# A change to a kernel

A Trainium2 kernel in raw Bass. Each change is traced through the code before it is run; then its result is given, and at the end why.

## The inputs

From the reference program:

~~~python
D_MODEL = 2048
BATCH = 1
SEQ = 256
DEPTH = 1
GRID_W = 64
D_MIX = D_MODEL
NH_A = 4
DH_A = D_MIX // 2 // NH_A
W_A = NH_A * DH_A
NH_B = 8
DH_B = (D_MIX - W_A) // NH_B
W_B = NH_B * DH_B
CHUNK = 64
WIN_ROWS_MAX = 8
WIN_COLS = 16
D_FF = ((8 * D_MODEL // 3 + 255) // 256) * 256
CONV_W = 3
N_MOD = 6
N_GATES = 4 * NH_A
IN_SIZES = (W_A, W_A, W_A, W_A, N_GATES, W_B, W_B, W_B)
IN_COLS = sum(IN_SIZES)
IN_SPLITS = tuple(int(s) for s in np.cumsum(IN_SIZES)[:-1])
EPS = 1e-6
DEPTH_2 = 2
N_MIXERS = 2
N_A = (DEPTH_2 + N_MIXERS - 1) // N_MIXERS
N_B = DEPTH_2 // N_MIXERS
NORM_EPS = 1e-6
SGU_BLOCK = 128
SGU_WIDTH = 2 * D_MODEL
SGU_GROUPS = 16
SGU_GROUP_DIM = SGU_WIDTH // SGU_GROUPS
MLA_HEADS = 16
Q_LORA_RANK = 448
KV_LORA_RANK = 512
QK_NOPE_DIM = 128
QK_ROPE_DIM = 64
V_HEAD_DIM = 128
MLA_WIDTH = MLA_HEADS * V_HEAD_DIM
ROPE_THETA = 10000.0
Q_BLOCK = 128
_drawn_inputs = setup_inputs
def setup_inputs(seed=0):
    out = dict(first_inputs(seed))
    for name, value in second_inputs(seed + 1).items():
        if name != "x":
            out[name + "_2"] = value
    return out
def setup_inputs(seed=0):
    import zlib
    import numpy as np
    out = dict(_drawn_inputs(seed))
    spreads = {}
    factors = {'g_norm1': 8.0,
     'g_head_a': 8.0,
     'rpb': 8.0,
     'g_norm2': 8.0,
     'conv_b': 8.0,
     'ada_b_2': 3.246,
     'post_g_2': 2.752,
     'sgu_norm_g_2': 6.012,
     'sgu_b_s_2': 5.077,
     'mla_q_norm_g_2': 8.0,
     'mla_kv_norm_g_2': 3.817}
    for name, (base, spread) in spreads.items():
        noise = np.random.default_rng([zlib.crc32(name.encode()), seed]).standard_normal(out[name].shape)
        drawn = base * np.exp(spread * noise) if base else spread * noise
        out[name] = __import__('jax').numpy.asarray(drawn.astype(out[name].dtype))
    for name, factor in factors.items():
        out[name] = (out[name] * factor).astype(out[name].dtype)
    return out
~~~

## The kernel

This version passes the check below. Parts that the changes do not touch are left out, as marked.

~~~python
from contextlib import ExitStack
import concourse.bass as bass
import numpy as np
from concourse import mybir
F32 = mybir.dt.float32
F32R = mybir.dt.float32r
ALU = mybir.AluOpType
ACT = mybir.ActivationFunctionType
AX = mybir.AxisListType
P = 128
D = 2048
KC = D // P
T = 256
TT = T // P
WCOLS = 512
PIECE = 2048
SLOTS = 4
HSLOTS = 3
AHEAD = 2
ASLOTS = 4
# ... lines 21 to 23 left out
NH_A, DH_A = 4, 256
NH_B, DH_B = 8, 128
GRID_W, WIN_COLS = 64, 16
# ... lines 27 to 32 left out
MH, NOPE, ROPE, VD = 16, 128, 64, 128
QR, KVR = 448, 512
HEADW = NOPE + 2 * ROPE + NOPE
SCALE_A = DH_A ** -0.5
# ... lines 37 to 43 stand in the diff
TOKENS = {"va": 2, "vb": 2, "sgu_v": 8, "sgu_out": 4, "mla_v": 4, "mla_out": 4}
PARTS = {"mla_v": 1, "sgu_out": 8}
HALVED = ["ka", "qa", "qb", "kb", "oa", "w_up0", "w_up1", "sgu_u", "sgu_z", "lat", "mla_z"]
W_IN = ["ka", "qa", "va", "qb", "kb", "vb", "oa"]
STAGES = W_IN + ["w_out", "w_up0", "w_down0", "w_up1", "w_down1", "sgu_v", "sgu_u", "sgu_z", "sgu_out", "lat", "mla_z",
# ... lines 49 to 62 left out
TOTAL = _q
STAGE_OF = [(n, j) for n in STAGES for j in range(NPIECES[n])]
SH1, SC1, GA1, SH2, SC2, GA2, S0, C0, G0, S1, C1, G1 = range(12)
UNITS = 4
UCOLS = D // UNITS
# ... lines 68 to 73 stand in the diff
ADA_AT, _p = {}, FIRST_UNITS * APIECES
for _s, _j, _slots, _n in ADA_SPANS:
# ... lines 76 to 79 left out
assert _p == 12 * UNITS * APIECES
FOLDS = [(GA1, 1), (SH2, 2), (GA2, 1), (S0, 2), (G0, 1), (S1, 2), (G1, 1)]
FOLD_UNITS = 12
BLOCK = 32
# ... lines 84 to 90 stand in the diff
PAIRS = KC // 2
NORMS = ["norm2", "final"]
ADDED = {n: (PAIRS - 1) * (i + 1) for i, n in enumerate(NORMS)}
SQUARED = {n: PAIRS * (i + 1) for i, n in enumerate(NORMS)}
# ... lines 95 to 104 left out
class Chain:
    def __init__(self, eng, sem):
        self.eng, self.sem, self.count = eng, sem, 0
    def link(self, ins):
        ins.then_inc(self.sem, 1)
        self.count += 1
        self.eng.wait_ge(self.sem, self.count)
def build(nc, a):
    with ExitStack() as ctx:
        base = (nc.sbuf_base + 63) // 64 * 64
        cursor = [0]
        def at_(name, shape, offset, dt=F32):
            assert base + 4 * (offset + int(np.prod(shape[1:]))) <= nc.sbuf_usable_end, name
            return nc.alloc_sbuf_tensor_at(name, shape, dt, offset=base + 4 * offset)
        def sb(name, shape, dt=F32):
# ... lines 120 to 122 left out
        def sem(name):
            return ctx.enter_context(nc.semaphore(name))
# ... lines 125 to 129 left out
        w_lo = at_("w_lo", [P, SLOTS, PIECE], o_raw, F32R)
        w_hi = sb("w_hi", [P, HSLOTS, PIECE], F32R)
        ada = sb("ada", [P, ASLOTS, APIECE])
        acc = sb("acc", [P, UCOLS])
        fold = sb("fold", [P, FOLD_UNITS, UCOLS // BLOCK])
        sel = sb("sel", [P, 2 * P - BLOCK])
        par = sb("par", [P, NPAR])
        mods = sb("mods", [P, 12 * KC])
        csil = sb("csil", [P, 2, KC])
        gain = sb("gain", [P, 5, KC])
        ident = sb("ident", [P, P])
        ones = sb("ones", [P, P])
        rstd = sb("rstd", [P, T])
# ... lines 143 to 146 left out
        nt = sb("nt", [P, 4, T])
        stat = sb("stat", [P, 2, 32])
        small_b = sb("small_b", [P, 2, 4, 2])
        small_m = sb("small_m", [P, 4, 4, 2])
        o_work = cursor[0]
# ... lines 152 to 161 stand in the diff
        an = qa
        va = work("va", [P, TT, 1024], 4096)
        mask_a = work("mask_a", [P, 2, 512], 6144)
# ... lines 165 to 178 left out
        wmask = at_("wmask", [P, GRID_W], o_ssq + 80)
# ... lines 180 to 219 left out
        pm = [ctx.enter_context(nc.psum_tensor(f"pm{b}", [P, 512], F32)) for b in range(2)]
        px = [ctx.enter_context(nc.psum_tensor(f"px{b}", [P, 512], F32)) for b in range(4)]
        pv = ctx.enter_context(nc.psum_tensor("pv", [P, 512], F32))
        ps = ctx.enter_context(nc.psum_tensor("ps", [P, 512], F32))
        ring = [pm[0], pm[1], ps]
# ... lines 225 to 227 left out
        ident_in = sem("ident_in")
        mask_in = sem("mask_in")
        x_in = sem("x_in")
        mix_const_in = sem("mix_const_in")
        wmask_in = sem("wmask_in")
        bias_in = sem("bias_in")
        mla_const_in = sem("mla_const_in")
        hi_ready = sem("hi_ready")
# ... lines 236 to 242 stand in the diff
        fold_summed = sem("fold_summed")
        fold_taken = sem("fold_taken")
        silu_c = sem("silu_c")
# ... lines 246 to 257 left out
        xn_ready = sem("xn_ready")
        hh_ready = sem("hh_ready")
        h_ready = sem("h_ready")
# ... lines 261 to 263 left out
        gw_hi_ready = sem("gw_hi_ready")
        gw_lo_ready = sem("gw_lo_ready")
        gate_ps = sem("gate_ps")
        gate_rows = sem("gate_rows")
# ... lines 268 to 344 left out
        ada_full = [sem(f"ada_full{s}") for s in range(2 * ASLOTS)]
# ... lines 346 to 349 left out
        def flat(ap):
            return ap.rearrange("p a b -> p (a b)")
        def pcol(name, c, rows=slice(0, P)):
            c = c + PCOL[name]
            return par[rows, c:c + 1] if isinstance(c, int) else par[rows, bass.ds(c, 1)]
        def pcols(name, n, c=0):
            return par[:, PCOL[name] + c:PCOL[name] + c + n]
        def mod(v, c):
            c = c + v * KC
            return mods[:, c:c + 1] if isinstance(c, int) else mods[:, bass.ds(c, 1)]
        def over(ap, n):
            return ap.unsqueeze(1).to_broadcast([ap.shape[0], n, ap.shape[1]])
        def halves(ap, n=2):
            return ap.rearrange("p (a b) -> p a b", a=n)
        def whole(ap):
            return ap.bitcast(F32)
        def both(ap):
            return lambda c: (ap[:, c, :], ap[:, c, 0:T])
# ... lines 368 to 377 left out
        def halved(stage, c):
            return HBASE[stage] + c + 1
# ... lines 380 to 407 stand in the diff
            sp.wait_ge(out_done, PAIRS * 16)
        @block.tensor
        def _(pe):
            def fold_group(n):
                v, count = FOLDS[n]
                if n == 0:
                    pe.wait_ge(sel_in, 16)
# ... lines 415 to 421 stand in the diff
                    lo = P - BLOCK - BLOCK * j
                    mm = pe.matmul(pv[:, 0:count * KC], sel[:, lo:lo + P], src[:, :, j], start=(j == 0), stop=(j == 3))
                mm.then_inc(fold_summed, 1)
            def columns(stage, c, src, need=None, late=None, order=None):
                n = UBASE[stage] + c
                dst, kc, parts = ring[n % 3], 0, COLUMNS[stage][1]
                if n >= 3:
                    pe.wait_ge(bank_free[n % 3], n // 3)
                for part in range(parts):
                    q = piece(stage, c * parts + part)
                    count = elems(q) // P
                    if late is not None:
                        late()
                    pe.wait_ge(lo_ready, q + 1)
                    wh, wl = (halves(w[:, s, 0:count * P], count) for w, s in ((w_hi, q % HSLOTS), (w_lo, q % SLOTS)))
                    for n_, k in enumerate(order or range(count)):
                        if need is not None and kc % 4 == 0:
                            need(kc // 4)
                        hl, hi = src(kc - n_ + k)
                        last = part == parts - 1 and n_ == count - 1
                        pe.matmul(dst[:, :], wh[:, k, :], hl, start=(kc == 0), stop=False, skip_group_check=True)
                        mm = pe.matmul(dst[:, 0:T], wl[:, k, :], hi, start=False, stop=last, skip_group_check=True)
                        kc += 1
                    mm.then_inc(piece_done, 1)
            def column_pair(stage, src, need):
# ... lines 447 to 450 left out
                for kc in range(KC):
                    need(kc)
                    hl, hi = src(kc)
                    for c in range(2):
                        dst = ring[(n + c) % 3]
                        wh, wl = (halves(w[:, s, :], KC) for w, s in ((w_hi, (q + c) % HSLOTS), (w_lo, (q + c) % SLOTS)))
# ... lines 457 to 460 left out
            def tokens(stage, blk, need=None, after=None, src=h):
                n, parts = UBASE[stage] + TT * blk, PARTS.get(stage, 4)
                for part in range(parts):
                    q = piece(stage, parts * blk + part)
                    pe.wait_ge(lo_ready, q + 1)
                    wh, wl = (halves(w[:, s, :], 4) for w, s in ((w_hi, q % HSLOTS), (w_lo, q % SLOTS)))
                    for tt in range(TT):
# ... lines 468 to 470 left out
                        for k in range(4):
# ... lines 472 to 474 left out
                            h_hi, h_lo = src[:, kc, tt * P:(tt + 1) * P], src[:, kc, T + tt * P:T + (tt + 1) * P]
                            pe.matmul(dst[:, :], h_hi, wh[:, k, :], start=(kc == 0), stop=False, skip_group_check=True)
                            pe.matmul(dst[:, :], h_hi, wl[:, k, :], start=False, stop=False, skip_group_check=True)
                            mm = pe.matmul(dst[:, :], h_lo, wh[:, k, :], start=False, stop=(kc == 4 * parts - 1), skip_group_check=True)
                        if part == parts - 1 and tt == 0:
                            mm.then_inc(tokens_0, 1)
# ... lines 481 to 494 stand in the diff
                    pe.wait_ge(sqg_added, PAIRS - 1)
                else:
# ... lines 497 to 508 left out
            def h_needed(norm):
                return lambda kc: pe.wait_ge(h_ready, H_NORMS.index(norm) * KC + kc + 1)
            def stage_columns(stage, need=None):
                if need is not None:
                    column_pair(stage, both(h), need)
# ... lines 514 to 539 stand in the diff
                    for free, n in last_freed("qa"):
# ... lines 541 to 621 left out
            for part in W_IN:
                if part in TOKENS:
                    for blk in range(TOKENS[part]):
# ... lines 625 to 631 stand in the diff
                        order=[*range(8, KC), *range(8)] if c == 0 else None)
# ... lines 633 to 766 left out
            def scores(hn):
                j = hn % HBANKS
                A = bank_a[j]
# ... lines 770 to 835 left out
        def _(act):
            chain = Chain(act, act_step)
            def split(q):
                if q >= HSLOTS:
                    act.wait_ge(piece_done, q - HSLOTS + 1)
                n = elems(q)
# ... lines 842 to 848 stand in the diff
                if ahead and q + AHEAD < TOTAL:
                    split(q + AHEAD)
                for p in ADA_AT.get(q - 1, ()):
                    if p + ASLOTS < 12 * UNITS * APIECES:
                        load_ada(p + ASLOTS)
            def first_half(stage, c, dst, src=None):
                act.wait_ge(piece_done, done(stage, c))
                act.activation(dst, bank(stage, c)[:, 0:T], ACT.Copy).then_inc(half_out, 1)
            def summed(stage, c):
                act.wait_ge(*freed(stage, c))
            def squares(name, p, src):
                if p:
                    act.wait_ge(sq_added, p + ADDED[name] - (PAIRS - 1))
                act.activation(flat(sqt[:, :, :]), src, ACT.Square).then_inc(sq_ready, 1)
# ... lines 863 to 891 stand in the diff
                act.wait_ge(gate_rows, 1)
                chain.link(act.activation(gates[0:GROW, 3, :], gates[0:GROW, 2, :], ACT.Exp))
                act.activation(gates[0:GROW, 3, :], gates[0:GROW, 3, :], ACT.Ln, bias=1.0).then_inc(gate_exp, 1)
            def a_head_scores(hd_):
                for d in range(2):
                    r = hd_ + 32 * d
                    act.wait_ge(a_arg, 2 * hd_ + d + 1)
                    for sc in range(TT):
                        act.activation(decay[:, d, sc * T:(sc + 1) * T], decay[:, d, sc * T:(sc + 1) * T], ACT.Exp,
                                       bias=bcol[:, sc, r:r + 1])
# ... lines 902 to 905 left out
            def gate_out(lo, hi):
                summed("oa", hi - 1)
                act.activation(oa[:, lo:hi, :], oa[:, lo:hi, :], ACT.Sigmoid).then_inc(oa_gated, hi - lo)
            def b_wave(w):
                if 0 <= w - 1 < NH_B:
# ... lines 911 to 914 left out
                    act.activation(flat(pt_b[hd_ % 2][:, :, :]), px[hd_ % 4][:, :], ACT.Copy).then_inc(b_ptsb, 1)
                if 0 <= w - 2:
                    act.wait_ge(b_num, w - 1)
                    act.activation(ob[:, w - 2, :], px[(w - 2) % 4][:, 0:T], ACT.Copy).then_inc(b_out, 1)
# ... lines 919 to 925 left out
            def mix_high(dst, src, c):
                act.activation(dst, src[:, c:c + 2, :], ACT.Copy).then_inc(mix_hi, 1)
# ... lines 928 to 935 stand in the diff
                if (part, j) == ("vb", 0):
# ... lines 937 to 943 left out
                if part in TOKENS:
                    if j % 4 == 3:
                        blk = j // 4
                        for tt in range(TT):
                            if tt == 0:
                                act.wait_ge(tokens_0, TBASE[part] + blk + 1)
                            else:
                                act.wait_ge(piece_done, piece(part, j + 1))
# ... lines 952 to 1185 left out
        def _(dve):
            chain = Chain(dve, dve_step)
            tt_ = dve.tensor_tensor
            ts_ = dve.tensor_scalar
            stt = dve.scalar_tensor_tensor
            def split(q):
                dve.wait_ge(hi_ready, q + 1)
                n = elems(q)
                tt_(w_lo[:, q % SLOTS, 0:n], raw[:, q % SLOTS, 0:n], whole(w_hi[:, q % HSLOTS, 0:n]),
                    ALU.subtract).then_inc(lo_ready, 1)
# ... lines 1196 to 1202 stand in the diff
                        ins = ts_(dst, w, c, None, ALU.mult)
                    else:
                        ins = stt(dst, w, c, dst, ALU.mult, ALU.add)
                    if r == 0:
                        chain.link(ins)
                if k == APIECES - 1:
                    chain.link(ins)
                    turned = ada[:, p % ASLOTS, 0:UCOLS]
# ... lines 1211 to 1217 stand in the diff
                dve.wait_ge(fold_summed, n + 1)
# ... lines 1219 to 1229 stand in the diff
                    split(q + AHEAD)
                if urgent is not None:
                    urgent()
                for p in ADA_AT.get(q, ()):
                    add_ada(p)
# ... lines 1235 to 1252 stand in the diff
                chain.link(dve.memset(flat(ssq[:, :, :]), 0.0))
            def add_squares(name, p):
                dve.wait_ge(sq_ready, p + 1 + SQUARED[name] - PAIRS)
                tt_(ssq[:, :, :], ssq[:, :, :], sqt[:, :, :], ALU.add).then_inc(sq_added, 1)
            def rsqrt_mean(name, width, half=0, dst=rstd, src=pn):
                dve.wait_ge(ss_ready, SUMS[{"final": "finalg", "kv": "q"}.get(name, name)])
                ts_(rstd[:, :], src[:, half * T:(half + 1) * T], 1.0 / width, EPS, ALU.mult, ALU.add).then_inc(ms_ready, 1)
                dve.wait_ge(std_ready, SUMS[name])
                chain.link(dve.reciprocal(dst[:, :], rstd[:, :]))
            def modulation(norm, g, gc, scale):
                chain.link(stt(gain[:, H_NORMS.index(norm), :], mods[:, scale * KC:(scale + 1) * KC], 1.0, pcols(g, KC, gc),
                               ALU.add, ALU.mult))
            def normed(norm, shift):
                k = H_NORMS.index(norm)
                def xn(kc):
                    stt(nt[:, kc % 4, :], x[:, kc, :], gain[:, k, kc:kc + 1], rstd[:, :], ALU.mult, ALU.mult).then_inc(xn_ready, 1)
                for kc in range(3):
                    xn(kc)
                for kc in range(KC):
                    if norm == "pre0" and kc in PRE0_SPLITS:
                        split(piece("sgu_v", PRE0_SPLITS[kc]))
                    dve.wait_ge(hh_ready, k * KC + kc + 1)
                    stt(h[:, kc, T:2 * T], nt[:, kc % 4, :], mod(shift, kc), whole(h[:, kc, 0:T]), ALU.add, ALU.subtract).then_inc(h_ready, 1)
                    if kc + 3 < KC:
                        if kc:
                            dve.wait_ge(h_ready, k * KC + kc)
                        xn(kc + 3)
            def residual(stage, c, gate):
                dve.wait_ge(piece_done, done(stage, c))
                xc, src = x[:, c, :], bank(stage, c)
                chain.link(stt(xc, src[:, 0:T], mod(gate, c), xc, ALU.mult, ALU.add))
                stt(xc, src[:, T:2 * T], mod(gate, c), xc, ALU.mult, ALU.add).then_inc(freed(stage, c)[0], 1)
# ... lines 1285 to 1311 stand in the diff
                    chain.link(stt(gates[G, 1, :], gates[G, 1, :], 0.0, gates[G, 3, :], ALU.min, ALU.subtract))
                    for rows, step in ((slice(0, NH_A), 1), (slice(32, GROW), -1)):
                        chain.link(dve.tensor_tensor_scan(gates[rows, 4, ::step], ones[rows, 0:1].to_broadcast([NH_A, T]),
                                                          gates[rows, 1, ::step], 0.0, ALU.mult, ALU.add))
                    chain.link(tt_(gates[G, 5, :], gates[G, 0, :], gates[G, 4, :], ALU.subtract))
                elif n == 2:
                    for rows, step in ((slice(0, NH_A), 1), (slice(32, GROW), -1)):
                        chain.link(dve.tensor_tensor_scan(gates[rows, 6, ::step], gates[rows, 5, ::step], gates[rows, 5, ::step],
                                                          -3.0e38, ALU.max, ALU.max))
                    chain.link(ts_(neg_rows[G, 0:T], gates[G, 6, :], -1.0, None, ALU.mult))
                    stt(neg_rows[G, T:2 * T], gates[G, 4, :], -1.0, gates[G, 6, :], ALU.mult, ALU.subtract).then_inc(rows_ready, 1)
                else:
                    dve.wait_ge(bcol_ps, 1)
                    dve.tensor_copy(flat(bcol[:, :, :]), px[1][:, 0:2 * GROW]).then_inc(bcol_ready, 1)
# ... lines 1326 to 1346 left out
            def a_head_norm(hd_):
# ... lines 1348 to 1351 left out
                for ec in range(2):
                    ins = stt(an[:, 2 * hd_ + ec, :], hf[:, ec, :], pcol("ghead", 2 * hd_ + ec), expm[:, 0, :], ALU.mult, ALU.mult)
                ins.then_inc(a_out, 1)
            bias_rows = flat(bias_b[:, :, :])
            def b_scale(hd_):
                j = hd_ % 2
                dve.wait_ge(b_exp, hd_ + 1)
                chain.link(dve.reciprocal(small_b[:, j, 3, :], small_b[:, j, 2, :]))
                for tt in range(TT):
                    ins = ts_(s_b[j][:, tt, :], s_b[j][:, tt, :], small_b[:, j, 3, tt:tt + 1], None, ALU.mult)
                ins.then_inc(b_probs, 1)
            def b_arguments(hd_):
# ... lines 1364 to 1367 left out
                for tt in range(TT):
                    lo = hd_ * 6 * GRID_W + (2 - 2 * tt) * GRID_W
                    ins = stt(s_b[j][:, tt, :], px[hd_ % 4][:, tt * T:(tt + 1) * T], SCALE_B, bias_rows[:, lo:lo + T],
# ... lines 1371 to 1373 left out
                ts_(small_b[:, j, 1, :], small_b[:, j, 0, :], -1.0, None, ALU.mult).then_inc(b_negmax, 1)
            def gated(p):
                dve.wait_ge(oa_gated, 2 * p + 2)
                pair = oa[:, 2 * p:2 * p + 2, :]
                tt_(pair, pair, an[:, 2 * p:2 * p + 2, :], ALU.mult).then_inc(a_gated, 1)
            def mix_low(dst, src, c, n):
# ... lines 1380 to 1391 stand in the diff
                    dve.wait_ge(bias_in, 16)
                    dve.wait_ge(wmask_in, 16)
                    chain.link(tt_(bias_b[:, :, :], bias_b[:, :, :], over(wmask[:, :], NH_B * 6), ALU.add))
                if (part, j) == ("oa", 7):
# ... lines 1396 to 1401 stand in the diff
                    for p in range(3):
                        gated(p)
# ... lines 1404 to 1668 left out
    mask_a = np.zeros((P, 2, TT, T), f)
# ... lines 1670 to 1691 left out
    sel = np.zeros((P, 2 * P - BLOCK), f)
# ... lines 1693 to 1704 left out
def lay_out(i):
# ... lines 1706 to 1709 left out
    par = np.zeros((P, NPAR), f)
    def put(name, cols, c=0):
        par[:cols.shape[0], PCOL[name] + c:PCOL[name] + c + cols.shape[1]] = cols
# ... lines 1713 to 1722 left out
    put("pre", columns_of(i["pre_g_2"].reshape(-1)))
    put("post", columns_of(i["post_g_2"].reshape(-1)))
    put("gsgu", columns_of(i["sgu_norm_g_2"][0]))
# ... lines 1726 to 1747 stand in the diff
    up = i["w_up"][0]
    u, g = up[:, :D_FF].reshape(D, FC, 1, P), up[:, D_FF:].reshape(D, FC, 1, P)
    up = np.concatenate([g, u], axis=2)
# ... lines 1751 to 1757 left out
    for half in range(2):
        dr = np.arange(6) + 5 - half
# ... lines 1760 to 1767 stand in the diff
    ws = i["sgu_w_s_2"][0].transpose(0, 2, 1)
    bs = np.broadcast_to(i["sgu_b_s_2"][0][:, None, :], (GROUPS, P, P))
    d["mix"] = np.ascontiguousarray(np.stack([ws, bs], axis=2).reshape(GROUPS // 2, 2, P, 2, P).transpose(0, 2, 1, 3, 4)).reshape(GROUPS // 2, P, 2, 2 * P)
# ... lines 1771 to 1796 left out
~~~

## The check

Each version is built for the chip and then run in the instruction-level simulator with its race detector on. The run must end, and the outputs must be finite and agree with the reference within bounds. A version can fail by a data race, a semaphore race, a deadlock, NaN or inf, wrong values, a read of memory that it has not written, or a refusal by the build. The simulator fills memory that was never written with NaN and refuses most reads of bytes that still belong to an earlier tile.

## Change 1, to the kernel above

~~~diff
--- before.py
+++ after.py
@@ -37,7 +37,8 @@
 SCALE_B = DH_B ** -0.5
 SCALE_M = (NOPE + ROPE) ** -0.5
 GROW = 36
-GPAD = KC * GROW + P - GROW
+GWIDE = 64 + GROW
+GPAD = KC * GWIDE + P - GWIDE
 COLUMNS = {"ka": (8, 1), "qa": (8, 1), "oa": (8, 1), "qb": (8, 1), "kb": (8, 1), "w_out": (16, 1),
            "w_up0": (2 * FH, 1), "w_down0": (16, 2), "w_up1": (2 * FH, 1), "w_down1": (16, 2), "sgu_u": (SC, 1),
            "sgu_z": (SC, 1), "lat": (8, 1), "mla_z": (16, 1)}
@@ -68,6 +69,13 @@
 APIECES = 8
 APIECE = D // P // APIECES * UCOLS
 FIRST_UNITS = 2 * UNITS
+QUARTERS = 4
+FIRST_PIECES = QUARTERS * KC
+K_PE = [3, 6, 9, 12]
+FIRST_LOADS = [KC + 3, 2 * KC - 1, 2 * KC + 3]
+K_DVE = [k for k in range(KC) if k not in K_PE]
+FIRST_SPLITS = [(1, 11), (2, 10), (2, 15)]
+FIRST_USED = QUARTERS * len(K_DVE)
 ADA_SPANS = [("ka", 2, 14, 24), ("va", 0, 8, 14), ("qb", 0, 16, 20), ("vb", 0, 15, 17), ("w_out", 0, 13, 21),
              ("w_up0", 0, 40, 32), ("w_down0", 0, 32, 24), ("w_up1", 0, 44, 24), ("w_down1", 0, 26, 16), ("sgu_v", 0, 32, 40),
              ("sgu_u", 0, 32, 24), ("sgu_z", 0, 32, 24), ("sgu_out", 0, 28, 24), ("lat", 0, 20, 16)]
@@ -84,7 +92,7 @@
 PCOL, _n = {}, 0
 for _name, _cols in [("c", KC), ("c2", KC), ("bias", 12 * KC), ("g1", KC), ("ghead", 8), ("g2", KC),
                      ("conv", FC * 4), ("gfinal", KC), ("pre", 2 * KC), ("post", 2 * KC), ("gsgu", SC),
-                     ("gq", 4), ("gkv", 4), ("bi", 1), ("bf", 1)]:
+                     ("gq", 4), ("gkv", 4), ("bi", 1)]:
     PCOL[_name] = _n
     _n += _cols
 NPAR = _n
@@ -152,10 +160,11 @@
         def work(name, shape, offset, dt=F32):
             return at_(name, shape, o_work + offset, dt)
         e1 = work("e1", [P, ASLOTS, APIECE], 0)
-        acc_first = work("acc_first", [P, 2, 2, UCOLS], 13312)
-        gw_lo = work("gw_lo", [P, 2, GPAD], 4096, F32R)
-        gw_hi = work("gw_hi", [P, 2, GPAD], 7168, F32R)
-        gw = work("gw", [P, 2, GPAD], 9216)
+        acc_first = work("acc_first", [P, 2, 2 * UCOLS], 13312)
+        row = work("row", [P, 2 * UCOLS], 15360)
+        gw_lo = work("gw_lo", [P, GPAD], 4096, F32R)
+        gw_hi = work("gw_hi", [P, GPAD], 7168, F32R)
+        gw = work("gw", [P, GPAD], 9216)
         gates = work("gates", [P, 8, T], 11264)
         ka = work("ka", [P, 8, T], 0)
         qa = work("qa", [P, 8, T], 2048)
@@ -236,7 +245,8 @@
         lo_ready = sem("lo_ready")
         piece_done = sem("piece_done")
         ada_used = sem("ada_used")
-        first_even = sem("first_even")
+        ada_rowed = sem("ada_rowed")
+        row_copied = sem("row_copied")
         unit_summed = sem("unit_summed")
         unit_taken = sem("unit_taken")
         sel_in = sem("sel_in")
@@ -380,28 +390,39 @@
         def elems(q):
             stage, j = STAGE_OF[q]
             return {"w_down0": 11 * P, "w_down1": 11 * P, "heads": 4 * HEADW}.get(stage, PIECE)
+        def first_buf(p):
+            return ada[:, p % 8, :] if p % 8 < ASLOTS else e1[:, p % 8 - ASLOTS, :]
+        def first_used(p):
+            q, k = divmod(p, KC)
+            if k in K_PE:
+                return ada_rowed, q * len(K_PE) + K_PE.index(k) + 1
+            return ada_used, q * len(K_DVE) + K_DVE.index(k) + 1
+        def ada_used_by(p):
+            return first_used(p) if p < FIRST_PIECES else (ada_used, p - FIRST_PIECES + FIRST_USED + 1)
         block = ctx.enter_context(nc.Block())
         @block.sync
         def _(sp):
             sp.dma_start(par[:, :], a["par"]).then_inc(const_in, 16)
-            for u in range(FIRST_UNITS):
-                if u == 1:
-                    sp.dma_start(flat(gw[:, :, :]), a["gate_w"]).then_inc(mix_const_in, 16)
-                if u == 2:
-                    sp.dma_start(flat(x[:, :, :]), a["x"]).then_inc(x_in, 16)
-                    sp.dma_start(ident[:, :], a["ident"]).then_inc(ident_in, 16)
-                for k in range(APIECES):
-                    if u:
-                        sp.wait_ge(ada_used, u * APIECES + (k + 1 - APIECES))
-                    buf = ada[:, k, :] if k < ASLOTS else e1[:, k - ASLOTS, :]
-                    sp.dma_start(buf, a["ada"][u * APIECES + k]).then_inc(ada_full[k], 16)
-            sp.dma_start(flat(mask_a[:, :, :]), a["mask_a"]).then_inc(mask_in, 16)
-            sp.dma_start(sel[:, :], a["sel"]).then_inc(sel_in, 16)
-            for q, (stage, j) in enumerate(STAGE_OF):
+            sp.dma_start(flat(x[:, :, :]), a["x"]).then_inc(x_in, 16)
+            def load_piece(q):
+                stage, j = STAGE_OF[q]
                 if q >= SLOTS:
                     sp.wait_ge(piece_done, q - SLOTS + 1)
                 src = a["w_in"][q] if stage in W_IN else a[stage][j]
                 sp.dma_start(raw[:, q % SLOTS, 0:elems(q)], src).then_inc(slot_full[q % SLOTS], 16)
+            for p in range(FIRST_PIECES):
+                if p >= 8:
+                    sp.wait_ge(*first_used(p - 8))
+                sp.dma_start(first_buf(p), a["ada"][p]).then_inc(ada_full[p % 8], 16)
+                if p == 7:
+                    sp.dma_start(gw[:, :], a["gate_w"]).then_inc(mix_const_in, 16)
+                    sp.dma_start(ident[:, :], a["ident"]).then_inc(ident_in, 16)
+                if p in FIRST_LOADS:
+                    load_piece(FIRST_LOADS.index(p))
+            sp.dma_start(flat(mask_a[:, :, :]), a["mask_a"]).then_inc(mask_in, 16)
+            sp.dma_start(sel[:, :], a["sel"]).then_inc(sel_in, 16)
+            for q in range(len(FIRST_LOADS), TOTAL):
+                load_piece(q)
             for p in range(PAIRS):
                 sp.wait_ge(out_ready, p + 1)
                 sp.dma_start(a["out"][:, 2 * p * T:2 * (p + 1) * T], flat(x[:, 2 * p:2 * p + 2, :])).then_inc(out_done, 16)
@@ -415,7 +436,7 @@
                     pe.wait_ge(unit_taken, FIRST_UNITS)
                 else:
                     pe.wait_ge(fold_taken, n)
-                pe.wait_ge(ada_used, (v + count) * UNITS * APIECES)
+                pe.wait_ge(*ada_used_by((v + count) * UNITS * APIECES - 1))
                 s = v * UNITS % FOLD_UNITS
                 src = fold[:, s:s + count * UNITS, :].rearrange("p u (c j) -> p (u c) j", j=P // BLOCK)
                 for j in range(P // BLOCK):
@@ -481,14 +502,31 @@
                     mm.then_inc(piece_done, 1)
                     if after is not None:
                         after(parts * blk + part)
-            def sum_first(u):
-                pe.wait_ge(ada_used, u * APIECES + APIECES)
-                if u:
-                    pe.wait_ge(unit_taken, u)
-                for c in range(UCOLS // P):
-                    for r in range(2):
-                        mm = pe.matmul(pv[:, c:c + 1], acc_first[:, u % 2, r, c * P:(c + 1) * P], ones[:, 0:1], start=(r == 0), stop=(r == 1))
-                mm.then_inc(unit_summed, 1)
+            def row_piece(q, k):
+                p = q * KC + k
+                if k == K_PE[0] and q:
+                    pe.wait_ge(row_copied, 2 * q)
+                pe.wait_ge(ada_full[p % 8], (p // 8 + 1) * 16)
+                for v in range(2):
+                    mm = pe.matmul(px[1 + v][0:1, :], csil[:, 0, k:k + 1], first_buf(p)[:, v * UCOLS:(v + 1) * UCOLS],
+                                   start=(k == K_PE[0]), stop=(k == K_PE[-1]))
+                mm.then_inc(ada_rowed, 1)
+            def turn_row(q):
+                if q:
+                    pe.wait_ge(unit_taken, 2 * q)
+                for v in (1, 0):
+                    pe.wait_ge(row_copied, 2 * q + 2 - v)
+                    for c in range(4):
+                        j = 4 * v + c
+                        pe.matmul(pv[:, j:j + 1], row[0:1, j * P:(j + 1) * P], ones[0:1, 0:1], start=(j == 4), stop=False,
+                                  skip_group_check=True)
+                pe.wait_ge(ada_used, (q + 1) * len(K_DVE))
+                for v in (1, 0):
+                    for c in range(4):
+                        j = 4 * v + c
+                        mm = pe.matmul(pv[:, j:j + 1], acc_first[:, q % 2, j * P:(j + 1) * P], ones[:, 0:1], start=False, stop=True,
+                                       skip_group_check=True)
+                    mm.then_inc(unit_summed, 1)
             def sum_squares(name, half=0):
                 total, last = (ssqg, sqtg) if half else (ssq, sqt)
                 if half:
@@ -514,26 +552,66 @@
                 for c in range(2 if need is not None else 0, COLUMNS[stage][0]):
                     columns(stage, c, both(h))
             pe.wait_ge(ones_set, 1)
-            for u in range(3):
-                sum_first(u)
             for p in range(PAIRS):
                 pe.wait_ge(x_sq, p + 1)
                 for j in range(2):
                     mm = pe.matmul(pn[:, 0:T], ones[:, :], pre_bufs[p % 4][:, j, :], start=(p + j == 0), stop=(p + j == PAIRS))
                 mm.then_inc(x_sq_taken if p < PAIRS - 1 else ss_ready, 1)
-            for u in range(3, FIRST_UNITS):
-                sum_first(u)
+            pe.wait_ge(silu_c, 1)
+            def gate_part(q):
+                pe.wait_ge(gw_lo_ready, 1)
+                for kc in range(4 * q, 4 * q + 4):
+                    pe.wait_ge(h_ready, kc + 1)
+                    h_hi, h_lo, dst, cols = h[:, kc, 0:T], h[:, kc, T:2 * T], px[0][:, 0:T], slice(kc * GWIDE, kc * GWIDE + P)
+                    pe.matmul(dst, gw_hi[:, cols], h_hi, start=(kc == 0), stop=False)
+                    pe.matmul(dst, gw_hi[:, cols], h_lo, start=False, stop=False)
+                    mm = pe.matmul(dst, gw_lo[:, cols], h_hi, start=False, stop=(kc == KC - 1))
+                if q == QUARTERS - 1:
+                    mm.then_inc(gate_ps, 1)
+            def column_part(c, q):
+                pe.wait_ge(lo_ready, c + 1)
+                wh, wl = halves(w_hi[:, c, :], KC), halves(w_lo[:, c, :], KC)
+                for kc in range(4 * q, 4 * q + 4):
+                    pe.wait_ge(h_ready, kc + 1)
+                    hl, hi = both(h)(kc)
+                    pe.matmul(ring[c][:, :], wh[:, kc, :], hl, start=(kc == 0), stop=False, skip_group_check=True)
+                    mm = pe.matmul(ring[c][:, 0:T], wl[:, kc, :], hi, start=False, stop=(kc == KC - 1), skip_group_check=True)
+                if q == QUARTERS - 1:
+                    mm.then_inc(piece_done, 1)
+            for k in K_PE:
+                row_piece(0, k)
+            turn_row(0)
+            for k in K_PE[:3]:
+                row_piece(1, k)
+            gate_part(0)
+            row_piece(1, K_PE[3])
+            turn_row(1)
+            row_piece(2, K_PE[0])
+            column_part(0, 0)
+            for k in K_PE[1:3]:
+                row_piece(2, k)
+            gate_part(1)
+            column_part(0, 1)
+            row_piece(2, K_PE[3])
+            turn_row(2)
+            row_piece(3, K_PE[0])
+            for q in range(2):
+                column_part(1, q)
+            row_piece(3, K_PE[1])
+            for q in range(2):
+                column_part(2, q)
+            row_piece(3, K_PE[2])
+            gate_part(2)
+            column_part(0, 2)
+            row_piece(3, K_PE[3])
+            turn_row(3)
+            column_part(1, 2)
+            column_part(2, 2)
+            column_part(0, 3)
+            column_part(1, 3)
+            gate_part(3)
+            column_part(2, 3)
             pe.wait_ge(ident_in, 16)
-            pe.wait_ge(gw_lo_ready, 1)
-            for kc in range(KC):
-                pe.wait_ge(h_ready, kc + 1)
-                h_hi, h_lo = h[:, kc, 0:T], h[:, kc, T:2 * T]
-                for g in range(2):
-                    dst, cols = px[0][:, g * T:(g + 1) * T], slice(kc * GROW, kc * GROW + P)
-                    pe.matmul(dst, gw_hi[:, g, cols], h_hi, start=(kc + g == 0), stop=False, skip_group_check=True)
-                    pe.matmul(dst, gw_hi[:, g, cols], h_lo, start=False, stop=False, skip_group_check=True)
-                    mm = pe.matmul(dst, gw_lo[:, g, cols], h_hi, start=False, stop=(kc == KC - 1), skip_group_check=True)
-            mm.then_inc(gate_ps, 1)
             def a_head_scores(hd_):
                 pe.wait_ge(rows_ready, 1)
                 if hd_ == 0:
@@ -625,7 +703,8 @@
                         tokens(part, blk, after=lambda j: w_in_after(part, j))
                 else:
                     for c in range(8):
-                        columns(part, c, both(h))
+                        if part != "ka" or c >= len(FIRST_LOADS):
+                            columns(part, c, both(h))
                         w_in_after(part, c)
             for c in range(KC):
                 columns("w_out", c, mixed, (lambda g: pe.wait_ge(mix_ready, 2 * (g + 1))) if c == 0 else None,
@@ -842,7 +921,7 @@
                 act.wait_ge(slot_full[q % SLOTS], (q // SLOTS + 1) * 16)
                 act.activation(w_hi[:, q % HSLOTS, 0:n], raw[:, q % SLOTS, 0:n], ACT.Copy).then_inc(hi_ready, 1)
             def load_ada(p):
-                act.wait_ge(ada_used, p + 1 - ASLOTS)
+                act.wait_ge(*ada_used_by(p - ASLOTS if p >= FIRST_PIECES + ASLOTS else p - 8))
                 act.dma_start(ada[:, p % ASLOTS, :], a["ada"][p]).then_inc(ada_full[p % ASLOTS], 16)
             def begin(stage, j=0, ahead=True):
                 q = piece(stage, j)
@@ -863,29 +942,46 @@
             def root(name):
                 act.wait_ge(ms_ready, SUMS[name])
                 act.activation(rstd[:, :], rstd[:, :], ACT.Sqrt).then_inc(std_ready, 1)
-            def modulate(norm, shift):
+            def modulate(norm, shift, chunks=range(KC)):
                 k = H_NORMS.index(norm)
-                for kc in range(KC):
+                for kc in chunks:
                     if norm == "pre0" and kc in PRE0_SPLITS:
                         split(piece("sgu_v", PRE0_SPLITS[kc]))
                     act.wait_ge(xn_ready, k * KC + kc + 1)
                     act.activation(h[:, kc, 0:T], nt[:, kc % 4, :], ACT.Identity, bias=mod(shift, kc)).then_inc(hh_ready, 1)
             act.wait_ge(const_in, 16)
             act.activation(flat(csil[:, :, :]), pcols("c", 2 * KC), ACT.Silu).then_inc(silu_c, 1)
-            act.wait_ge(mix_const_in, 16)
-            act.activation(flat(gw_hi[:, :, :]), flat(gw[:, :, :]), ACT.Copy).then_inc(gw_hi_ready, 1)
             act.wait_ge(x_in, 16)
             for p in range(PAIRS):
                 if p >= 4:
                     act.wait_ge(x_sq_taken, p - 3)
                 act.activation(pre_bufs[p % 4], x[:, 2 * p:2 * p + 2, :], ACT.Square).then_inc(x_sq, 1)
+            act.wait_ge(mix_const_in, 16)
+            act.activation(gw_hi[:, :], gw[:, :], ACT.Copy).then_inc(gw_hi_ready, 1)
             root("norm1")
+            def copy_rows(q):
+                act.wait_ge(ada_rowed, len(K_PE) * (q + 1))
+                if q:
+                    act.wait_ge(unit_summed, 2 * q)
+                for v in (1, 0):
+                    act.activation(row[0:1, v * UCOLS:(v + 1) * UCOLS], px[1 + v][0:1, :], ACT.Copy).then_inc(row_copied, 1)
+            def first_chunks(q):
+                act.wait_ge(unit_taken, 2 * q + 2)
+                modulate("norm1", SH1, range(4 * q, 4 * q + 4))
+            copy_rows(0)
+            first_chunks(0)
             split(0)
+            copy_rows(1)
+            first_chunks(1)
+            split(1)
+            split(2)
+            copy_rows(2)
+            first_chunks(2)
+            copy_rows(3)
+            first_chunks(3)
+            act.dma_start(wmask[:, :], a["wmask"]).then_inc(wmask_in, 16)
             for k in range(ASLOTS):
                 load_ada(FIRST_UNITS * APIECES + k)
-            split(1)
-            act.dma_start(wmask[:, :], a["wmask"]).then_inc(wmask_in, 16)
-            modulate("norm1", SH1)
             act.wait_ge(unit_summed, FIRST_UNITS)
             act.dma_start(flat(bias_b[:, :, :]), a["bias_b"]).then_inc(bias_in, 16)
             def gate_logs():
@@ -928,8 +1024,10 @@
             w_in_dst = {"ka": ka, "qa": qa, "va": va, "oa": oa, "qb": qb, "kb": kb, "vb": vb}
             for part, j in W_IN_PIECES:
                 dst = w_in_dst[part]
-                begin(part, j)
                 if (part, j) == ("ka", 0):
+                    split(3)
+                begin(part, j, part != "ka" or j >= 2)
+                if (part, j) == ("ka", 2):
                     gate_logs()
                 if (part, j) in B_WAVES and 0 < B_WAVES[part, j] <= NH_B:
                     b_exponent(B_WAVES[part, j] - 1)
@@ -1196,7 +1294,7 @@
             def add_ada(p):
                 u, k = divmod(p, APIECES)
                 cond, dst = 0 if u < 6 * UNITS else 1, acc[:, :]
-                dve.wait_ge(ada_full[p % ASLOTS], p // ASLOTS * 16 + 16 - FIRST_UNITS * 16)
+                dve.wait_ge(ada_full[p % ASLOTS], p // ASLOTS * 16 + 16 - FIRST_PIECES // 8 * 16)
                 for r in range(2):
                     w, c = ada[:, p % ASLOTS, r * UCOLS:(r + 1) * UCOLS], csil[:, cond, 2 * k + r:2 * k + r + 1]
                     if k + r == 0:
@@ -1211,7 +1309,7 @@
                     chain.link(dve.transpose(turned, acc[:, :]))
                     ins = dve.tensor_reduce(fold[:, u % FOLD_UNITS, :], turned.rearrange("p (j b) -> p j b", b=BLOCK), AX.X, ALU.add)
                 ins.then_inc(ada_used, 1)
-                dve.wait_ge(ada_used, p + 1)
+                dve.wait_ge(*ada_used_by(p))
             def take_group(n):
                 v, count = FOLDS[n]
                 cols = slice(v * KC, (v + count) * KC)
@@ -1219,11 +1317,12 @@
                 tt_(mods[:, cols], pv[:, 0:count * KC], par[:, PCOL["bias"] + v * KC:PCOL["bias"] + (v + count) * KC],
                     ALU.add).then_inc(fold_taken, 1)
                 dve.wait_ge(fold_taken, n + 1)
-            def take(u):
-                dve.wait_ge(unit_summed, u + 1)
-                bias = PCOL["bias"] + 4 * u
-                tt_(mods[:, 4 * u:4 * u + 4], pv[:, 0:4], par[:, bias:bias + 4], ALU.add).then_inc(unit_taken, 1)
-                dve.wait_ge(unit_taken, u + 1)
+            def take(q, v):
+                dve.wait_ge(unit_summed, 2 * q + 2 - v)
+                cols = slice(v * KC + 4 * q, v * KC + 4 * q + 4)
+                tt_(mods[:, cols], pv[:, 4 * v:4 * v + 4], par[:, PCOL["bias"] + cols.start:PCOL["bias"] + cols.stop],
+                    ALU.add).then_inc(unit_taken, 1)
+                dve.wait_ge(unit_taken, 2 * q + 2 - v)
             def begin(stage, j=0, urgent=None, ahead=True):
                 q = piece(stage, j)
                 if ahead and q + AHEAD < TOTAL:
@@ -1235,18 +1334,29 @@
             def second_half(stage, c, dst):
                 dve.wait_ge(half_out, halved(stage, c))
                 tt_(dst, dst, bank(stage, c)[:, T:2 * T], ALU.add).then_inc(freed(stage, c)[0], 1)
-            def first_piece(u, parity, k):
-                dve.wait_ge(ada_full[k], u * 16 + 16)
-                buf = ada[:, k, :] if k < ASLOTS else e1[:, k - ASLOTS, :]
-                for r in range(2):
-                    w, c = buf[:, r * UCOLS:(r + 1) * UCOLS], csil[:, 0, 2 * k + r:2 * k + r + 1]
-                    dst = acc_first[:, parity, r, :]
-                    if k == 0:
-                        ins = ts_(dst, w, c, None, ALU.mult)
-                    else:
-                        dve.wait_ge(first_even if r == 0 else ada_used, u * APIECES + k)
-                        ins = stt(dst, w, c, dst, ALU.mult, ALU.add)
-                    ins.then_inc(first_even if r == 0 else ada_used, 1)
+            def first_piece(q, k):
+                p = q * KC + k
+                dve.wait_ge(ada_full[p % 8], (p // 8 + 1) * 16)
+                dst, c = acc_first[:, q % 2, :], csil[:, 0, k:k + 1]
+                if k == 0:
+                    ins = ts_(dst, first_buf(p), c, None, ALU.mult)
+                else:
+                    dve.wait_ge(ada_used, q * len(K_DVE) + K_DVE.index(k))
+                    ins = stt(dst, first_buf(p), c, dst, ALU.mult, ALU.add)
+                ins.then_inc(ada_used, 1)
+            def first_xn(q):
+                take(q, 1)
+                cols = slice(4 * q, 4 * q + 4)
+                chain.link(stt(gain[:, 0, cols], mods[:, SC1 * KC + cols.start:SC1 * KC + cols.stop], 1.0, pcols("g1", 4, 4 * q),
+                               ALU.add, ALU.mult))
+                if q:
+                    dve.wait_ge(h_ready, 4 * q)
+                for kc in range(4 * q, 4 * q + 4):
+                    stt(nt[:, kc % 4, :], x[:, kc, :], gain[:, 0, kc:kc + 1], rstd[:, :], ALU.mult, ALU.mult).then_inc(xn_ready, 1)
+            def first_low(q):
+                for kc in range(4 * q, 4 * q + 4):
+                    dve.wait_ge(hh_ready, kc + 1)
+                    stt(h[:, kc, T:2 * T], nt[:, kc % 4, :], mod(SH1, kc), whole(h[:, kc, 0:T]), ALU.add, ALU.subtract).then_inc(h_ready, 1)
             def clear_squares(*more):
                 for buf in more:
                     dve.memset(flat(buf[:, :, :]), 0.0)
@@ -1285,27 +1395,30 @@
             dve.memset(ones[:, :], 1.0).then_inc(ones_set, 1)
             dve.memset(gates[0:GROW, :, :], 0.0)
             dve.wait_ge(silu_c, 1)
-            for u in range(FIRST_UNITS):
-                for k in range(APIECES):
-                    first_piece(u, u % 2, k)
-                if u:
-                    take(u - 1)
-                if u == 1:
-                    dve.wait_ge(gw_hi_ready, 1)
-                    tt_(gw_lo[:, :, :], gw[:, :, :], whole(gw_hi[:, :, :]), ALU.subtract).then_inc(gw_lo_ready, 1)
-                if u == 5:
-                    rsqrt_mean("norm1", D)
-            split(0)
-            take(FIRST_UNITS - 1)
-            modulation("norm1", "g1", 0, SC1)
-            normed("norm1", SH1)
-            split(1)
+            for q in range(QUARTERS):
+                for k in K_DVE:
+                    first_piece(q, k)
+                    if (q, k) == (0, 10):
+                        rsqrt_mean("norm1", D)
+                    if (q, k) == (0, 14):
+                        dve.wait_ge(gw_hi_ready, 1)
+                        tt_(gw_lo[:, :], gw[:, :], whole(gw_hi[:, :]), ALU.subtract).then_inc(gw_lo_ready, 1)
+                    if q and k == 4:
+                        first_xn(q - 1)
+                        take(q - 1, 0)
+                    if q and k == 7:
+                        first_low(q - 1)
+                    if (q, k) in FIRST_SPLITS:
+                        split(FIRST_SPLITS.index((q, k)))
+            first_xn(QUARTERS - 1)
+            take(QUARTERS - 1, 0)
+            first_low(QUARTERS - 1)
             G = slice(0, GROW)
             def gate_step(n):
                 if n == 0:
                     dve.wait_ge(gate_ps, 1)
                     chain.link(ts_(gates[G, 0, :], px[0][G, 0:T], pcol("bi", 0, G), None, ALU.add))
-                    chain.link(ts_(gates[G, 1, :], px[0][G, T:2 * T], pcol("bf", 0, G), None, ALU.add))
+                    chain.link(ts_(gates[G, 1, :], px[0][64:GWIDE, 0:T], pcol("bi", 0, slice(64, GWIDE)), None, ALU.add))
                     stt(gates[G, 2, :], gates[G, 1, :], -1.0, gates[G, 1, :], ALU.mult, ALU.min).then_inc(gate_rows, 1)
                 elif n == 1:
                     dve.wait_ge(gate_exp, 1)
@@ -1380,12 +1493,11 @@
                 dve.wait_ge(mix_hi, n)
                 tt_(dst[:, :, T:2 * T], src[:, c:c + 2, :], whole(dst[:, :, 0:T]), ALU.subtract).then_inc(mix_ready, 1)
             w_in_dst = {"ka": ka, "qa": qa, "oa": oa, "qb": qb, "kb": kb}
-            gate_step(0)
             for part, j in W_IN_PIECES:
                 w = B_WAVES.get((part, j), 0)
-                begin(part, j, (lambda: b_scale(w - 1)) if 0 < w <= NH_B else None)
-                if part == "ka" and j in (0, 1):
-                    gate_step(j + 1)
+                if (part, j) == ("ka", 0):
+                    split(3)
+                begin(part, j, (lambda: b_scale(w - 1)) if 0 < w <= NH_B else None, part != "ka" or j >= 2)
                 if (part, j) == ("qa", 0):
                     gate_step(3)
                 if (part, j) == ("qa", 4):
@@ -1396,6 +1508,8 @@
                     mix_low(hx[:, 4:6, :], ob, 4, 3)
                 if part not in TOKENS:
                     second_half(part, j, w_in_dst[part][:, j, :])
+                if part == "ka" and 1 <= j < 4:
+                    gate_step(j - 1)
                 if (part, j) == ("oa", 6):
                     mix_low(hx[:, 0:2, :], ob, 0, 1)
                     mix_low(hx[:, 2:4, :], ob, 2, 2)
@@ -1726,22 +1840,20 @@
     gq = i["mla_q_norm_g_2"][0]
     put("gq", columns_of(np.concatenate([gq[:384], np.zeros(64, f), gq[384:]])))
     put("gkv", columns_of(i["mla_kv_norm_g_2"][0]))
-    def gate_rows(v, first):
-        out = np.zeros(v.shape[:-1] + (GROW,), f)
-        out[..., 0:NH_A] = v[..., first * NH_A:(first + 1) * NH_A]
-        out[..., 32:GROW] = v[..., (first + 2) * NH_A:(first + 3) * NH_A]
+    def gate_rows(v):
+        out = np.zeros(v.shape[:-1] + (GWIDE,), f)
+        for n, at in enumerate((0, 64, 32, 96)):
+            out[..., at:at + NH_A] = v[..., n * NH_A:(n + 1) * NH_A]
         return out
-    put("bi", gate_rows(i["b_gates"][0], 0)[:, None])
-    put("bf", gate_rows(i["b_gates"][0], 1)[:, None])
+    put("bi", gate_rows(i["b_gates"][0])[:, None])
     d["par"] = par
     w = i["w_in"][0]
     q_a, k_a, v_a, o_a = (w[:, n * 1024:(n + 1) * 1024] for n in range(4))
     gw = w[:, 4096:4112]
     q_b, k_b, v_b = (w[:, 4112 + n * 1024:4112 + (n + 1) * 1024] for n in range(3))
-    gate_w = np.zeros((P, 2, GPAD), f)
-    for g in range(2):
-        gate_w[:, g, :KC * GROW] = gate_rows(gw, g).reshape(KC, P, GROW).transpose(1, 0, 2).reshape(P, -1)
-    d["gate_w"] = gate_w.reshape(P, -1)
+    gate_w = np.zeros((P, GPAD), f)
+    gate_w[:, :KC * GWIDE] = gate_rows(gw).reshape(KC, P, GWIDE).transpose(1, 0, 2).reshape(P, -1)
+    d["gate_w"] = gate_w
     d["w_in"] = np.concatenate([blocks(k_a), blocks(q_a), wide_blocks(v_a), blocks(q_b), blocks(k_b), wide_blocks(v_b),
                                 blocks(o_a)])
     d["w_out"] = blocks(i["w_out"][0])
@@ -1760,8 +1872,9 @@
         rows.append(rpb[:, dr][:, :, dc].transpose(2, 0, 1, 3).reshape(GRID_W, -1))
     d["bias_b"] = np.concatenate(rows)
     ada = np.concatenate([i["w_ada"][0], i["ada_w_2"][0], i["ada_w_2"][1]], axis=1)
+    first = ada[:, 0:2 * D].reshape(KC, P, 2, QUARTERS, UCOLS).transpose(3, 0, 1, 2, 4).reshape(-1, P, APIECE)
     ada = ada.reshape(APIECES, KC // APIECES, P, 12 * UNITS, UCOLS).transpose(3, 0, 2, 1, 4)
-    d["ada"] = np.ascontiguousarray(ada).reshape(-1, P, APIECE)
+    d["ada"] = np.concatenate([first, np.ascontiguousarray(ada).reshape(-1, P, APIECE)[FIRST_PIECES:]])
     w = i["sgu_w_in_2"][0]
     d["sgu_u"], d["sgu_z"] = blocks(w[:, 0:SGU_W]), blocks(w[:, 2 * SGU_W:])
     d["sgu_v"] = wide_blocks(w[:, SGU_W:2 * SGU_W])
~~~

### Trace

1. The diff, in order.
- Constants: GWIDE = 100, GPAD = 1628, QUARTERS 4, FIRST_PIECES 64, K_PE, K_DVE (12 entries), FIRST_LOADS = [19, 31, 35], FIRST_USED = 48; the "bf" column goes.
- Work area: acc_first becomes [P,2,1024], `row` is new at 15360, and the gw buffers become [P,1628].
- Semaphores: first_even gives way to ada_rowed and row_copied.
- SP: x is loaded before the ada pieces, weight pieces 0 to 2 among the ada pieces.
- PE: row_piece (px[1], px[2]), turn_row (pv), gate_part (px[0]), column_part (ring banks).
- ACT: copy_rows, first_chunks, moved splits, load_ada waits.
- DVE: take(q, v), first_piece, first_xn, first_low, later gate steps.
- Host: gate and ada layouts.

2. Do the buffers overlap? APIECE is 1024, so e1 covers 0..4096. gw_lo covers 4096..5724, mask_a 6144..7168, gw_hi 7168..8796, gw 9216..10844, gates 11264..13312, acc_first 13312..15360 and row 15360..16384. These are disjoint. The last gate slice is 1500..1628, exactly GPAD. The place of pre_bufs and the bank of pn are left out.

3. Does the host layout match? Piece q*16+k holds rows of chunk k and, for v = 0, 1, columns v*2048 + 512q onward. The scalar is csil[:,0,k]. take puts pv[:,4v:4v+4] at mods column 16v+4q, which agrees. Gate groups 0,1,2,3 go to rows 0,64,32,96, so rows 0 and 32 are the old "first = 0" and rows 64 and 96 the old "first = 1". The second gate read starts both the PSUM input and the bias at partition 64. Only one tensor input is in PSUM, so the operand is legal.

4. Do the ada counts close? Piece 3 is signalled by ada_rowed 1, piece 0 by ada_used 1, and piece 63 by ada_used 36+12 = 48. Piece 64 gives 49. SP loads p = 8 after ada_used 1 and p = 11 after ada_rowed 1. Each ada_full receives eight loads, 128. add_ada(64) asks 256+16-128 = 144, the ninth load. load_ada(65) refills ada[:,1], last holding piece 57, and waits ada_rowed 15, its reader. load_ada(68) waits for piece 64. All close.

5. Is there a deadlock at the start? SP issues p = 0..7 with no wait, then gw and ident. DVE stops at (0,10) for ss_ready; ACT squares and PE sums supply it without any ada piece. ACT's root needs gw, already issued after p = 7. DVE then finishes quarter 0, and PE's turn_row(0) gets row_copied 1 and 2 and ada_used 12. No cycle.

6. A middle trip: gate_part(0) waits h_ready 4, from first_low(0) after (1,7), piece 23. SP needs piece 15 used, done. PE has already issued row pieces 19, 22 and 25. first_chunks(0) needs unit_taken 2, given after (1,4). Then row piece 28 needs piece 20, used at (1,4). In quarter 2, column_part(0,0) needs lo_ready 1, given at (1,11); loading piece 0 followed p = 19. Weight pieces 1 and 2 follow p = 31 and 35, and the DVE splits at (2,10) and (2,15) come after the ACT splits behind first_chunks(1).

7. Last trip: gate_part(2) needs h_ready 12, from (3,7), piece 55, which needs piece 47. Row piece 60 needs 52. turn_row(3) needs row_copied 8 and ada_used 48. DVE then waits unit_summed 7. The chain ends.

8. Are nt, row and acc_first safe to reuse? first_xn(q) waits h_ready 4q, after ACT's reads were observed through hh_ready. copy_rows(q) waits unit_summed 2q, after PE's reads of row. first_piece(2,0) follows take(0,0) at (1,4), after both sums of quarter 0. row_piece(q,3) waits row_copied 2q before it restarts px[1] and px[2]. These close.

9. Are the flags in pv right? Only j = 4 has start, and it clears the bank's bits. The other seven columns overwrite, then the acc_first products add. The 128-column stationary covers all quadrants. The next start waits `unit_taken, 2 * q`, so the values are right.

10. Is pv left alone while DVE reads it? In the second loop of turn_row, `for v in (1, 0)`, `mm.then_inc(unit_summed, 1)` stands inside the v loop. After j = 7 the count is 2q+1, and PE goes straight on to write pv[:,0:1] to pv[:,3:4], with no wait. take(q,1) waits `2 * q + 2 - v` = 2q+1 and reads pv[:,4:8]. The columns differ, but pv is one [P,512] fp32 tensor, exactly one bank, and all 128 partitions are used on both sides. The Trainium skill's PSUM page says a TensorE write and a VectorE read in one bank and quadrant at once collide, disjoint columns included.

11. Does the schedule keep them apart by chance? For q = 0 DVE first does pieces k = 0, 1, 2, 4 of quarter 1, which may delay the read. For q = 3 nothing stands between: DVE issues piece 63, whose ada_used 48 releases PE, and goes directly to `first_xn(QUARTERS - 1)`, hence take(3,1), waiting for unit_summed 7. The increment that wakes it is the one after which PE still has four fp32 matmuls into pv. No semaphore orders these with the read. The removed sum_first had one increment after its last matmul, and take waited on that. Also, rsqrt_mean for "kv" waits for the "q" sum even though it reads only its own half of the bank, in keeping with bank-wise separation.

12. Remaining places. column_part gives piece_done in the order 0, 1, 2, and columns skips c < 3, so c = 3 waits bank_free as before. split(3) waits piece_done 1, and begin at j = 2 goes on with split 4, so no split is lost. gate_step(0) runs after ka 1; ACT's gate_logs at ka 2 gets gate_rows. gate_step(2) now runs after ka 3; where PE waits rows_ready first is in w_in_after, left out. px[1] and px[2] are separate banks for the ACT copies, and PE writes neither during them.

13. Weighing: arithmetic, counts and the start-up chain close. The one printed fault is the same-bank pair in pv, unordered in every quarter and facing a DVE already waiting in the last. The values would be right, so it matters only as a bank conflict. The forecast is a data race on PSUM bank pv, between take(q,1) and the v = 0 matmuls of turn_row(q); the doubt is whether the detector counts disjoint columns of one bank.

Verdict before the run: it fails with a data race (chance of passing: 35 in 100).

### Result

The version failed with a data race.

~~~text
PsumBankConflict: PSUM bank conflict (core 0): DVE READ(pv) and the earlier PE WRITE(pv) both use PSUM bank 6, partitions 0-31, and nothing orders them: the earlier instruction is PE instruction #40 and engine DVE is only synchronized with PE instructions through #36.
Prior Instruction I-1164 :  PE Matmult out=[dt.float32@pv_set+3:[[512, 128], [1, 1]]] in=[dt.float32@ones_63_set:[[128, 128], [1, 1]], dt.float32@acc_first_72_set+384:[[2048, 128], [1, 128]]] start_tensor_calc=False stop_tensor_calc=True tile_size=(128, 128) tile_position=(0, 0)  update:S[unit_summed]++1
Current Instruction I-18395 : DVE TensorTensor wait:S[unit_summed]>=1 out=[dt.float32@mods_59_set+16:[[192, 128], [1, 4]]] in=[dt.float32@pv_set+4:[[512, 128], [1, 4]], dt.float32@par_58_set+48:[[561, 128], [1, 4]]] op=AluOpType.add  update:S[unit_taken]++1
~~~

## Trying a fix

Steps 10 and 11 found this. PE instruction #40 is the j = 3 matmul of turn_row(0), and #36 is its j = 7 matmul, which completes unit_summed 1. Both of take's reads of pv must wait for the second increment, 2 * q + 2.

~~~diff
--- before.py
+++ after.py
@@ -1319,5 +1319,5 @@
                 dve.wait_ge(fold_taken, n + 1)
             def take(q, v):
-                dve.wait_ge(unit_summed, 2 * q + 2 - v)
+                dve.wait_ge(unit_summed, 2 * q + 2)
                 cols = slice(v * KC + 4 * q, v * KC + 4 * q + 4)
                 tt_(mods[:, cols], pv[:, 4 * v:4 * v + 4], par[:, PCOL["bias"] + cols.start:PCOL["bias"] + cols.stop],
~~~

The second increment follows the last pv matmul of turn_row(q), and the next turn_row waits unit_taken 2 * q + 2, so no TensorE write to pv is open during either read. Those last matmuls need only ada_used and row_copied, already supplied, so no cycle arises and no count changes. The remaining risk is a fault hidden so far: the bank of pn, or the first rows_ready wait in the left-out w_in_after against the later gate_step(2). Chance of passing: 77 in 100.

The patched version passed the check.

The run confirms that the unordered pair in `pv` is gone and that no fault hidden behind it stops the check; the patched version was not run on a chip. The patch cures the fault. It gives up the early `take(q, 1)` beside the v = 0 products.

"need only ada_used and row_copied" is false: for q above 0, `turn_row` also waits `unit_taken, 2 * q`. DVE gives that count in `take(q - 1, 0)`, before it reaches `take(q, 1)`, so there is still no cycle. After q = 3 there is no next `turn_row`; there `fold_group(0)` waits `unit_taken, FIRST_UNITS`, which is 8. "must wait" holds only while the v = 1 and v = 0 columns share the bank `pv` and PE does not wait between them; a PE wait for `unit_taken` 2q+1 before the v = 0 products is another place, untested.

## Why change 1 failed

The rule goes by PSUM bank and 32-partition quadrant and not by address, as the Trainium skill's PSUM page states. Before the change, `sum_first` gave its increment after the last matmul, and the next one waited for `unit_taken`, so PE and DVE never held the bank together.

On a chip. The page reports PSUM_COLLISION (status 1004) and wrong read data when such accesses overlap. With q = 3, DVE reaches the wait at once, so overlap is likely there; not run.

The trace in hindsight. The forecast before the first run was right, and step 10 decided it. Step 11 argued timing from q = 3; the checker needed just the missing order and reported q = 0, which step 10 covered. Steps 4 and 10 hold on a recount: `ada_used` 48 and 49, `ada_full` 144, `ada_rowed` 15. The first result settles step 13's doubt: disjoint columns of one bank do count. Step 13's "The values would be right" is too strong: it holds only where the accesses do not overlap, since a colliding read can return wrong data. Step 2 left `pre_bufs` and the bank of `pn` open, and step 12 the wait in `w_in_after`, because those lines are left out; the patched version passed, so none of them made the check fail.

To carry over. When one completion signal for a PSUM bank is split into several so that a reader can start early, check whether a TensorE write after the signal, to the same bank and a quadrant that is read, is left unordered with the read, even in other columns.
